# A change to a kernel

A Trainium2 kernel in Tile. Each change is traced through the code before it is run; then its result is given, and at the end why.

## The inputs

From the reference program:

~~~python
D_MODEL = 1024
BATCH = 1
SEQ = 512
DEPTH = 1
CHUNK = 64
D_MIX = D_MODEL
D_A = D_MIX // 2
D_B = D_MIX - D_A
H_A = 8
DH_A = D_A // H_A
H_B = 8
DH_B = D_B // H_B
SGU_BLOCK = 128
Q_BLOCK = 128
D_FF = 2816
N_SUB = 3
OFF_Z_A = 0
OFF_Q = 2 * D_A
OFF_K = OFF_Q + D_B
OFF_V = OFF_K + D_B
OFF_F = OFF_V + D_B
N_IN = OFF_F + H_B
EPS = 1e-6
NEG_INF = -1e30
kernel_name = 'hybrid_sgu_fox_macaron_block'
_first_inputs = setup_inputs
_narrow_inputs = setup_inputs
_drawn_inputs = setup_inputs
def setup_inputs(seed: int = 0) -> dict:
    key = jax.random.key(seed)
    ks = jax.random.split(key, 20)
    f32 = jnp.float32
    n = lambda k, shape, s: jax.random.normal(k, shape, f32) * s
    return {
        'x': n(ks[0], (BATCH, SEQ, D_MODEL), 1.0),
        'c': n(ks[1], (BATCH, D_MODEL), 1.0),
        'w_ada': n(ks[2], (DEPTH, D_MODEL, N_SUB * 3 * D_MODEL), 0.1 * D_MODEL ** -0.5),
        'b_ada': n(ks[3], (DEPTH, N_SUB * 3 * D_MODEL), 0.01),
        'norm_pre_g': 1.0 + n(ks[4], (DEPTH, N_SUB, D_MODEL), 0.02),
        'norm_post_g': 1.0 + n(ks[5], (DEPTH, N_SUB, D_MODEL), 0.02),
        'ffn_w_gate': n(ks[6], (DEPTH, 2, D_MODEL, D_FF), D_MODEL ** -0.5),
        'ffn_w_up': n(ks[7], (DEPTH, 2, D_MODEL, D_FF), D_MODEL ** -0.5),
        'ffn_w_down': n(ks[8], (DEPTH, 2, D_FF, D_MODEL), D_FF ** -0.5),
        'w_in': n(ks[9], (DEPTH, D_MODEL, N_IN), D_MODEL ** -0.5),
        'sgu_ln_g': 1.0 + n(ks[10], (DEPTH, D_A), 0.02),
        'sgu_ln_b': n(ks[11], (DEPTH, D_A), 0.02),
        'sgu_w': n(ks[12], (DEPTH, H_A, SGU_BLOCK, SGU_BLOCK), SGU_BLOCK ** -0.5),
        'sgu_b': 1.0 + n(ks[13], (DEPTH, H_A, SGU_BLOCK), 0.02),
        'fox_b_f': 2.0 + n(ks[14], (DEPTH, H_B), 0.5),
        'gnorm_a_g': 1.0 + n(ks[15], (DEPTH, D_A), 0.02),
        'gnorm_b_g': 1.0 + n(ks[16], (DEPTH, D_B), 0.02),
        'w_out': n(ks[17], (DEPTH, D_MIX, D_MODEL), D_MIX ** -0.5),
    }
def setup_inputs(seed=0):
    import zlib
    import numpy as np
    out = dict(_first_inputs(seed))
    spreads = {}
    factors = {'norm_post_g': 2.973,
     'sgu_ln_g': 8.0,
     'sgu_ln_b': 8.0,
     'sgu_b': 7.465,
     'gnorm_a_g': 5.815,
     'gnorm_b_g': 5.674}
    for name, (base, spread) in spreads.items():
        noise = np.random.default_rng([zlib.crc32(name.encode()), seed]).standard_normal(out[name].shape)
        drawn = base * np.exp(spread * noise) if base else spread * noise
        out[name] = __import__('jax').numpy.asarray(drawn.astype(out[name].dtype))
    for name, factor in factors.items():
        out[name] = (out[name] * factor).astype(out[name].dtype)
    return out
def setup_inputs(seed=0):
    out = dict(_narrow_inputs(seed))
    wider = {'sgu_ln_g': 6.95, 'sgu_ln_b': 6.8, 'sgu_b': 6.5, 'gnorm_a_g': 4.9, 'gnorm_b_g': 4.91}
    for name, times in wider.items():
        mean = out[name].mean()
        out[name] = (mean + times * (out[name] - mean)).astype(out[name].dtype)
    return out
def setup_inputs(seed=0):
    import zlib
    import numpy as np
    out = dict(_drawn_inputs(seed))
    spreads = {}
    factors = {}
    for name, (base, spread) in spreads.items():
        noise = np.random.default_rng([zlib.crc32(name.encode()), seed]).standard_normal(out[name].shape)
        drawn = base * np.exp(spread * noise) if base else spread * noise
        out[name] = __import__('jax').numpy.asarray(drawn.astype(out[name].dtype))
    for name, factor in factors.items():
        out[name] = (out[name] * factor).astype(out[name].dtype)
    return out
~~~

## The kernel

This version passes the check below.

~~~python
from contextlib import ExitStack
import numpy as np
import concourse.bass as bass
import concourse.tile as tile
from concourse import mybir
from concourse._compat import with_exitstack
F32 = mybir.dt.float32
F32R = mybir.dt.float32r
BF16 = mybir.dt.bfloat16
I32 = mybir.dt.int32
AF = mybir.ActivationFunctionType
ALU = mybir.AluOpType
AX = mybir.AxisListType
P = 128
D = 1024
KT = D // P
T = 512
TT = T // P
HT = T // 2
FF = 2816
NF = FF // P
GROUPS = (range(0, 7), range(7, 14), range(14, 22))
NH = 8
DH = 64
NVF = NH * (DH + 1)
EPS = 1e-6
AHEAD = 2
LAG = 3
MM = 1 / 2400
FILL = (1.5, 1.7, 1.5, 1.4)
NDVE = 4
FIRST_K = {
    0: [(0, (0, 1))],
    1: [(0, (1, 2))],
    2: [(0, (2, 3))],
    3: [(0, (3, 4)), (1, (0, 4))],
    4: [(0, (4, 5)), (1, (4, 5))],
    5: [(0, (5, 6)), (1, (5, 6)), (2, (0, 6))],
    6: [(0, (6, 7)), (1, (6, 7)), (2, (6, 7))],
    7: [(0, (7, 8)), (1, (7, 8)), (2, (7, 8))],
}
WSLOT = 1040
GSLOT = 1024
HALVES = (slice(0, HT), slice(HT, T))
ALL = slice(0, T)
C_GPRE, C_GPOST, C_BADA, C_C, C_GA, C_GB, C_BS = 0, 24, 48, 120, 128, 132, 136
NCOL = 144
@with_exitstack
def kernel_body(ctx: ExitStack, tc: tile.TileContext, a: dict, out: bass.AP):
    nc = tc.nc
    PSUM = bass.MemoryType.PSUM
    cst = ctx.enter_context(tc.tile_pool(name="cst", bufs=1))
    xp = ctx.enter_context(tc.tile_pool(name="xp", bufs=4))
    hp_ = ctx.enter_context(tc.tile_pool(name="hp", bufs=8))
    yp_ = ctx.enter_context(tc.tile_pool(name="yp", bufs=4))
    wp = ctx.enter_context(tc.tile_pool(name="wp", bufs=8))
    rp = ctx.enter_context(tc.tile_pool(name="rp", bufs=2))
    t2p = ctx.enter_context(tc.tile_pool(name="t2p", bufs=4))
    c1p = ctx.enter_context(tc.tile_pool(name="c1p", bufs=1))
    smp = ctx.enter_context(tc.tile_pool(name="smp", bufs=2))
    ps_mm = ctx.enter_context(tc.tile_pool(name="ps_mm", bufs=6, space=PSUM))
    ps_ax = ctx.enter_context(tc.tile_pool(name="ps_ax", bufs=2, space=PSUM))
    def xtile(shape, dt, name):
        return xp.tile(shape, dt, tag="x", name=name)
    def htile(shape, dt, name):
        return hp_.tile(shape, dt, tag="h", name=name)
    def ytl(shape, dt, name):
        return yp_.tile(shape, dt, tag="y", name=name)
    def wtile(shape, dt, name):
        return wp.tile(shape, dt, tag="w", name=name)
    def t2(name, dt=F32):
        return t2p.tile([P, T], dt, tag="t2", name=name)
    def c1(name, dt=F32):
        return c1p.tile([P, HT], dt, tag="c1", name=name, bufs=5)
    def psmm(name):
        return ps_mm.tile([P, T], F32, tag="mm", name=name)
    def psax(name):
        return ps_ax.tile([P, T], F32, tag="ax", name=name)
    cols = cst.tile([P, NCOL], F32, name="cols")
    nc.sync.dma_start(cols, a["cols"])
    k128 = cst.tile([P, 3 * P], F32, name="k128")
    nc.sync.dma_start(k128, a["k128"])
    ident, fold, ones_d = (k128[:, i * P : (i + 1) * P] for i in range(3))
    eps_col = cst.tile([P, 1], F32, name="eps_col")
    nc.vector.memset(eps_col, EPS)
    x = []
    for k in range(KT):
        xk = cst.tile([P, T], F32, name=f"x{k}", tag=f"x{k}")
        nc.sync.dma_start(xk, a["xT"][:, k, :])
        x.append(xk)
    one_col = cst.tile([P, 1], F32, name="one_col")
    nc.vector.memset(one_col, 1.0)
    side = []
    def beside(gen):
        th = [gen, 0.0]
        side.append(th)
        return th
    def tick(us):
        for th in list(side):
            th[1] += us
            while th[1] > 0:
                step = next(th[0], None)
                if step is None:
                    side.remove(th)
                    break
                th[1] -= step
    def finish_side(th):
        for _ in th[0]:
            pass
        if th in side:
            side.remove(th)
    loads = []
    def expect(src, width):
        loads.append((src, width))
    arrived = []
    def load_next():
        if loads:
            src, width = loads.pop(0)
            raw = rp.tile([P, 2 * WSLOT], F32, tag="raw", name="raw")
            nc.sync.dma_start(raw[:, :width], src)
            arrived.append(raw)
    class Pair:
        def __init__(self, n):
            self.n, self.raw, self.u, self.done = n, arrived.pop(0), [None, None], 0
        def hi(self, j, alloc=None):
            w = [P, 2, WSLOT] if alloc is None else [P, 2, D]
            self.u[j] = (alloc or wtile)(w, F32R, "wu")
            nc.scalar.copy(self.u[j][:, 0, : self.n], self.raw[:, j * self.n : (j + 1) * self.n])
        def lo(self, j, eng=None):
            u, n = self.u[j], self.n
            (eng or nc.vector).tensor_sub(u[:, 1, :n], self.raw[:, j * n : (j + 1) * n], u[:, 0, :n].bitcast(F32))
            self.done += 1
            if self.done == 2:
                load_next()
    def pair(n, eng=None, alloc=None):
        p = Pair(n)
        for j in range(2):
            p.hi(j, alloc)
            p.lo(j, eng)
        return p.u
    def mm3(ps, lh, ll, rh, rl, start, stop):
        nc.tensor.matmul(ps, lhsT=lh, rhs=rh, start=start, stop=False)
        nc.tensor.matmul(ps, lhsT=lh, rhs=rl, start=False, stop=False)
        nc.tensor.matmul(ps, lhsT=ll, rhs=rh, start=False, stop=stop)
        return 3 * ps.shape[-1] * MM
    def rsqrt_col(dst, ms, shape, tag, scale=1.0):
        m, w, q, r = (smp.tile(shape, F32, tag=f"{tag}{i}", name=f"rs{i}") for i in range(4))
        nc.vector.tensor_scalar(m, ms, scale, EPS, op0=ALU.mult, op1=ALU.add)
        nc.vector.tensor_scalar(w.bitcast(I32), m.bitcast(I32), -0.5, float(0x5F3759DF), op0=ALU.mult, op1=ALU.add)
        nc.vector.tensor_mul(q, w, w)
        nc.vector.tensor_mul(q, q, m)
        nc.vector.tensor_scalar(r, q, 0.37551878, -1.2521337, op0=ALU.mult, op1=ALU.add)
        nc.vector.tensor_mul(q, q, r)
        nc.vector.scalar_tensor_tensor(w, q, 1.8766152, w, op0=ALU.add, op1=ALU.mult)
        nc.vector.scalar_tensor_tensor(q, w, -0.5, w, op0=ALU.mult, op1=ALU.mult)
        nc.vector.tensor_mul(q, q, m)
        nc.vector.scalar_tensor_tensor(dst, q, 1.5, w, op0=ALU.add, op1=ALU.mult)
    def rsqrt_row(ms, scale=1.0, gap=()):
        r = c1p.tile([P, HT], F32, tag="rstd", name="rstd", bufs=2)
        w, q = c1("rsw"), c1("rsq")
        nc.scalar.activation(w, ms, AF.Abs_reciprocal_sqrt, bias=eps_col, scale=scale)
        for g in gap:
            g()
        nc.vector.scalar_tensor_tensor(q, w, -0.5 * scale, w, op0=ALU.mult, op1=ALU.mult)
        nc.vector.scalar_tensor_tensor(q, ms, EPS / scale, q, op0=ALU.add, op1=ALU.mult)
        nc.vector.scalar_tensor_tensor(r, q, 1.5, w, op0=ALU.add, op1=ALU.mult)
        return r
    class SumSq:
        def __init__(self):
            self.acc = c1p.tile([P, HT], F32, tag="ssum", name="ssum", bufs=2)
            self.first = True
        def add(self, src):
            if self.first:
                nc.scalar.activation(self.acc, src, AF.Square)
                self.first = False
            else:
                sq = c1("sq")
                nc.scalar.activation(sq, src, AF.Square)
                nc.gpsimd.tensor_add(self.acc, self.acc, sq)
    sc = cst.tile([P, KT], F32, name="sc")
    nc.scalar.activation(sc, cols[:, C_C : C_C + KT], AF.Silu)
    mod = cst.tile([P, 9 * KT], F32, name="mod")
    G1 = [cst.tile([P, KT], F32, name=f"G1_{i}") for i in range(3)]
    G2 = [cst.tile([P, KT], F32, name=f"G2_{i}") for i in range(3)]
    def mod_load(kt):
        raws = []
        for i in range(2):
            raw = htile([P, 2, KT // 2, P], F32, "mraw0")
            src = a["w_ada"][0:2, kt, :, i * D // 2 : (i + 1) * D // 2]
            nc.sync.dma_start(raw, src.rearrange("j p (k n) -> p j k n", n=P))
            raws.append(raw)
        return raws
    def mod_first(kt, raws):
        work = ytl([P, 4, 2, P], F32, "mwork")
        acc = work[:, 0]
        for k in range(KT):
            src, by = raws[k // 4][:, :, k % 4, :], sc[:, k : k + 1]
            if k == 0:
                nc.vector.tensor_scalar(acc, src, by, None, op0=ALU.mult)
            elif k < NDVE:
                nc.vector.scalar_tensor_tensor(acc, src, by, acc, op0=ALU.mult, op1=ALU.add)
            else:
                pr = work[:, 1 + (k - NDVE) % 3]
                nc.scalar.activation(pr, src, AF.Copy, scale=by)
                if k > NDVE:
                    nc.gpsimd.tensor_add(pr, pr, work[:, 1 + (k - NDVE - 1) % 3])
                if k == KT - 1:
                    nc.gpsimd.tensor_add(acc, acc, pr)
        return acc
    def mod_sum(kt, acc):
        ps = psax("ps_mod")
        for j in range(2):
            nc.tensor.matmul(ps[:, j : j + 1], lhsT=acc[:, j], rhs=one_col, start=True, stop=True)
        for j in range(2):
            m = j * KT + kt
            nc.vector.tensor_add(mod[:, m : m + 1], ps[:, j : j + 1], cols[:, C_BADA + m : C_BADA + m + 1])
        mod_scale(0, slice(kt, kt + 1))
    red = {}
    def mod_load_late(j, kt, spare):
        raw = htile([P, D], F32, "mrawh") if spare else rp.tile([P, D], F32, tag="mraw", name="mraw", bufs=1)
        nc.sync.dma_start(raw, a["w_ada"][j, kt])
        return j, kt, raw
    def mod_late(j, kt, raw):
        rv = raw.rearrange("p (k n) -> p k n", k=KT)
        acc = c1p.tile([P, P], F32, tag="macc", name="macc", bufs=2)
        nc.vector.tensor_scalar(acc, rv[:, 0, :], sc[:, 0:1], None, op0=ALU.mult)
        for k in range(1, KT):
            nc.vector.scalar_tensor_tensor(acc, rv[:, k, :], sc[:, k : k + 1], acc, op0=ALU.mult, op1=ALU.add)
        tr = c1p.tile([P, P], F32, tag="mtr", name="mtr", bufs=1)
        nc.vector.transpose(tr, acc)
        if kt == 0:
            red[j] = smp.tile([P, 4 * KT], F32, tag="mred", name="mred")
        nc.vector.reduce_sum(red[j][:, 4 * kt : 4 * kt + 4], tr.rearrange("p (b r) -> p b r", r=32), axis=AX.X)
    def mod_fold(j):
        ps = psax("ps_mod")
        nc.tensor.matmul(ps[:, : 4 * KT], lhsT=fold, rhs=red[j], start=True, stop=True)
        for b in range(4):
            q = slice(32 * b, 32 * b + 32)
            src = ps[q, : 4 * KT].rearrange("p (t b) -> p t b", b=4)[:, :, b]
            nc.vector.tensor_add(mod[q, j * KT : (j + 1) * KT], src, cols[q, C_BADA + j * KT : C_BADA + (j + 1) * KT])
        if j % 3 == 2:
            mod_gate(j // 3)
        elif j % 3 == 1:
            mod_scale(j // 3, slice(0, KT))
    def mod_scale(i, ks):
        j = (3 * i + 1) * KT
        nc.vector.scalar_tensor_tensor(
            G1[i][:, ks], mod[:, j + ks.start : j + ks.stop], 1.0, cols[:, C_GPRE + i * KT + ks.start : C_GPRE + i * KT + ks.stop],
            op0=ALU.add, op1=ALU.mult)
    def mod_gate(i):
        j = (3 * i + 2) * KT
        nc.vector.scalar_tensor_tensor(
            G2[i], mod[:, j : j + KT], 1.0, cols[:, C_GPOST + i * KT : C_GPOST + (i + 1) * KT], op0=ALU.add, op1=ALU.mult)
        if i != 1:
            nc.vector.tensor_scalar(G2[i], G2[i], 0.5, None, op0=ALU.mult)
    xm = [None] * KT
    def shift(i, k):
        return mod[:, 3 * i * KT + k : 3 * i * KT + k + 1]
    def row_rstd(ssum, scale=1.0, gap=()):
        ps = psax("ps_stat")
        nc.tensor.matmul(ps[:, :HT], lhsT=ones_d, rhs=ssum, start=True, stop=True)
        return rsqrt_row(ps[:, :HT], scale, gap)
    def finish(i, cs, ysl, ss, gaps=((), ())):
        yield 1.0
        r = row_rstd(ss.acc, 1.0, gaps[0])
        yield 2.0
        ss2 = SumSq()
        z = [None] * KT
        for k in range(KT + 1):
            if k < KT:
                z[k] = c1("z")
                nc.vector.scalar_tensor_tensor(z[k], ysl(k, cs), G2[i][:, k : k + 1], r, op0=ALU.mult, op1=ALU.mult)
            if k:
                xs = x[k - 1][:, cs]
                nc.vector.tensor_add(xs, xs, z[k - 1])
                ss2.add(xs)
                yield 0.85
        yield 1.0
        r = row_rstd(ss2.acc, 1.0, gaps[1])
        yield 1.6
        yield from modulate(i + 1, cs, r)
    def modulate(i, cs, rstd):
        t = [None] * KT
        for k in range(KT + 2):
            if k < KT:
                if cs.start == 0 and k % 2 == 0:
                    xmt = xtile([P, 2, 2, T], F32R, f"xm{k}")
                    xm[k], xm[k + 1] = xmt[:, 0], xmt[:, 1]
                t[k] = c1("xt")
                nc.vector.scalar_tensor_tensor(t[k], x[k][:, cs], G1[i][:, k : k + 1], rstd, op0=ALU.mult, op1=ALU.mult)
                nc.scalar.activation(xm[k][:, 0, cs], t[k], AF.Identity, bias=shift(i, k))
            if k >= 2:
                nc.vector.scalar_tensor_tensor(xm[k - 2][:, 1, cs], t[k - 2], shift(i, k - 2),
                                               xm[k - 2][:, 0, cs].bitcast(F32), op0=ALU.add, op1=ALU.subtract)
                yield 0.9
    def finish_last(cs, ysl, ss):
        yield 1.0
        r = row_rstd(ss.acc)
        yield 2.0
        z = [None] * KT
        for k in range(KT + 1):
            if k < KT:
                z[k] = c1("z")
                nc.vector.scalar_tensor_tensor(z[k], ysl(k, cs), G2[2][:, k : k + 1], r, op0=ALU.mult, op1=ALU.mult)
            if k:
                xs = x[k - 1][:, cs]
                nc.vector.tensor_add(xs, xs, z[k - 1])
                nc.sync.dma_start(out[:, k - 1, cs], xs)
                yield 0.8
    def ffn(s, i, nskew, begun, units, behind, hook, half_done):
        h = [None] * NF
        ytile = {}
        def ysl(m, cs):
            return ytile[m // 2][:, m % 2, cs]
        def gate_up(f, cs):
            n = cs.stop - cs.start
            if f in begun:
                pg, pu = begun.pop(f)
            else:
                pg, pu = psmm("pg"), psmm("pu")
                for ps, u in zip((pg, pu), units[f]):
                    for k in range(KT):
                        c = slice(k * P, (k + 1) * P)
                        w = mm3(ps[:, :n], u[:, 0, c], u[:, 1, c], xm[k][:, 0, cs], xm[k][:, 1, cs], k == 0, k == KT - 1)
                        if k % 4 == 3:
                            tick(4 * w)
            if h[f] is None:
                h[f] = htile([P, 2, T], F32R, f"h{f}")
            sg = t2("sg")[:, :n]
            nc.scalar.activation(sg, pg[:, :n], AF.Silu)
            nc.vector.tensor_mul(sg, sg, pu[:, :n])
            nc.scalar.copy(h[f][:, 0, cs], sg)
            nc.vector.tensor_sub(h[f][:, 1, cs], sg, h[f][:, 0, cs].bitcast(F32))
        order = [o for o in ffn_order() if o[0] not in units]
        def ahead():
            if order:
                key, n = order.pop(0)
                units[key] = pair(n)
        if begun:
            ahead()
        for g, fs in enumerate(GROUPS):
            fs = list(fs)
            sk = fs[:nskew] if g == 0 else []
            for cs in HALVES if sk else ():
                for f in sk:
                    gate_up(f, cs)
                    if cs.start:
                        units.pop(f)
                        ahead()
                    else:
                        hook(f)
                if cs.start == 0:
                    finish_side(behind)
            for f in fs[len(sk):]:
                gate_up(f, ALL)
                units.pop(f)
                ahead()
                between(2 if g < 2 else 1, g < 2)
            nk = len(fs)
            final = g == len(GROUPS) - 1
            for cs in HALVES if final else (ALL,):
                n = cs.stop - cs.start
                ss = SumSq() if final else None
                for m in range(KT):
                    u = units[g, m // 2 * 2][m % 2]
                    ps = psmm("pd")
                    for kk, f in enumerate(fs):
                        c = slice(kk * P, (kk + 1) * P)
                        w = mm3(ps[:, :n], u[:, 0, c], u[:, 1, c], h[f][:, 0, cs], h[f][:, 1, cs], kk == 0, kk == nk - 1)
                        if kk % 4 == 3:
                            tick(4 * w)
                    if g == 0:
                        if m % 2 == 0:
                            ytile[m // 2] = ytl([P, 2, T], F32, f"y{m // 2}")
                        nc.scalar.copy(ysl(m, cs), ps)
                    else:
                        nc.vector.tensor_add(ysl(m, cs), ysl(m, cs), ps[:, :n])
                    if final:
                        ss.add(ysl(m, cs))
                        if cs.start and hook and i == 0:
                            hook(m)
                    else:
                        if m % 2 == 1:
                            ahead()
                        between(1, g == 0 or m < KT - 1)
                if final:
                    half_done(cs, ysl, ss)
    def ffn_order():
        for g, fs in enumerate(GROUPS):
            for f in fs:
                yield f, D
            for m in range(0, KT, 2):
                yield (g, m), len(fs) * P
    def expect_ffn(s):
        for key, n in ffn_order():
            expect(a["wgu"][s, key] if isinstance(key, int) else a[f"wd{key[0]}"][s, key[1] // 2], 2 * n)
    expect_ffn(0)
    for i in range(2):
        expect(a["wvf"][i], 4 * NVF)
    for j in range(2):
        for i in range(2):
            expect(a["wz"][j, i], 4 * T)
    expect(a["wqk"][0], 2 * D)
    expect(a["wsT"], NH * P)
    expect(a["trisel"], T + NH)
    for hp in range(1, NH // 2):
        expect(a["wqk"][hp], 2 * D)
    for j in range(2):
        for i in range(2):
            expect(a["wo"][j, i], 4 * T)
    expect_ffn(1)
    ctx.enter_context(tc.manual_schedule())
    m0 = []
    for k in range(4):
        m0.append(mod_load(k))
        if k in (0, 2):
            load_next()
    first = {}
    ss0 = t2("ss0")
    for k in range(KT):
        sq = ss0 if k == 0 else t2("sq0")
        nc.scalar.activation(sq, x[k], AF.Square)
        if k:
            nc.vector.tensor_add(ss0, ss0, sq)
    ps0 = psax("ps_stat")
    nc.tensor.matmul(ps0, lhsT=ones_d, rhs=ss0, start=True, stop=True)
    acc0 = {0: mod_first(0, m0[0])}
    rs0 = [rsqrt_row(ps0[:, cs]) for cs in HALVES]
    pend = {}
    def first_matmuls(k):
        for f, (k0, k1) in FIRST_K[k]:
            if f not in pend:
                pend[f] = psmm("pg"), psmm("pu")
            for kk in range(k0, k1):
                for ps, u in zip(pend[f], first[f]):
                    c = slice(kk * P, (kk + 1) * P)
                    mm3(ps, u[:, 0, c], u[:, 1, c], xm[kk][:, 0, :], xm[kk][:, 1, :], kk == 0, kk == KT - 1)
    for k in range(KT):
        if k % 4 == 0:
            xr = wtile([P, 4, T], F32, "xr")
        for r, cs in zip(rs0, HALVES):
            nc.vector.tensor_mul(xr[:, k % 4, cs], x[k][:, cs], r)
        if k in (0, 3, 5):
            f = len(first)
            first[f] = pair(D, nc.gpsimd if f == 2 else None)
        if k + 4 < KT:
            m0.append(mod_load(k + 4))
        if k + 1 < KT:
            acc0[k + 1] = mod_first(k + 1, m0[k + 1])
        mod_sum(k, acc0[k])
        if k % 2 == 0:
            xmt = xtile([P, 2, 2, T], F32R, f"xm{k}")
        xm[k] = xmt[:, k % 2]
        g = G1[0][:, k : k + 1]
        t = t2("xt0")
        nc.scalar.activation(xm[k][:, 0, :], xr[:, k % 4, :], AF.Identity, scale=g, bias=shift(0, k))
        nc.scalar.activation(t, xr[:, k % 4, :], AF.Identity, scale=g, bias=shift(0, k))
        nc.vector.tensor_sub(xm[k][:, 1, :], t, xm[k][:, 0, :].bitcast(F32))
        if k:
            first_matmuls(k - 1)
    first_matmuls(KT - 1)
    late = [(j, kt) for j in (2, 4, 3, 5, 7, 6, 8) for kt in range(KT)]
    held, folds = [], []
    def between(n, spare=False):
        while folds and folds[0][1] >= LAG:
            mod_fold(folds.pop(0)[0])
        for f in folds:
            f[1] += 1
        for i in range(n):
            if late and not held:
                held.append(mod_load_late(*late.pop(0), False))
            if held:
                j, kt, raw = held.pop(0)
                mod_late(j, kt, raw)
                if kt == KT - 1:
                    folds.append([j, 0])
        while late and len(held) < 1 + spare:
            held.append(mod_load_late(*late.pop(0), len(held) == 1))
    pv = [None] * 4
    def mix_hi(j):
        if j % 2 == 0:
            pv[j // 2] = Pair(2 * NVF if j < 4 else 2 * T)
        pv[j // 2].hi(j % 2)
    def mix_lo(j, eng=None):
        pv[j // 2].lo(j % 2, eng)
    def first_hook(m):
        if m < 4:
            mix_hi(m)
        elif m < 6:
            mix_lo(m - 2, nc.gpsimd)
        else:
            mix_hi(m - 2)
    chain = []
    def first_half_done(cs, ysl, ss):
        if cs.start == 0:
            gaps = (), (lambda: mix_lo(0), lambda: mix_lo(1))
        else:
            gaps = (lambda: mix_lo(4),), (lambda: mix_lo(5),)
        chain.append(beside(finish(0, cs, ysl, ss, gaps)))
    ffn(0, 0, 0, pend, {f: None for f in pend}, None, first_hook, first_half_done)
    kb16 = cst.tile([P, 2 * P], BF16, name="kb16")
    nc.sync.dma_start(kb16, a["kb16"])
    id16, msk16 = kb16[:, 0:P], kb16[:, P : 2 * P]
    fb = cst.tile([P, NH], F32, name="fb")
    nc.sync.dma_start(fb, a["rows"][0:1, 2 * T : 2 * T + NH].partition_broadcast(P))
    vaug = [None] * TT
    flog = cst.tile([P, TT, NH], F32, name="flog")
    vt, ut = [None] * 2, [None] * 2
    def vsl(tt):
        return vt[tt // 2][:, tt % 2, :]
    def usl(tt):
        return ut[tt // 2][:, tt % 2, :]
    def do_vf(tt, wvf):
        ts_ = slice(tt * P, (tt + 1) * P)
        hw = NVF // 2
        vaug[tt] = htile([P, NH, 2 * DH], F32R, f"va{tt}")
        for hf in range(2):
            ps = psmm("pvf")
            for k in range(KT):
                w = wvf[k // 2]
                o = (k % 2) * NVF + hf * hw
                c = slice(o, o + hw)
                t = mm3(ps[:, :hw], xm[k][:, 0, ts_], xm[k][:, 1, ts_], w[:, 0, c], w[:, 1, c], k == 0, k == KT - 1)
                if k % 4 == 3:
                    tick(4 * t)
            src = ps[:, :hw].rearrange("p (h e) -> p h e", e=DH + 1)
            for par in range(2):
                dst = vaug[tt][:, 4 * hf + par : 4 * hf + 4 : 2, :]
                hi, lo = (dst[:, :, 0:DH], dst[:, :, DH:]) if par == 0 else (dst[:, :, DH:], dst[:, :, 0:DH])
                sv = src[:, par::2, 0:DH]
                nc.scalar.copy(hi, sv)
                nc.vector.tensor_sub(lo, sv, hi.bitcast(F32))
            nc.vector.tensor_add(flog[:, tt, 4 * hf : 4 * hf + 4], src[:, :, DH], fb[:, 4 * hf : 4 * hf + 4])
    def zmm(wz, tt):
        ps = psmm("pz")
        ts_ = slice(tt * P, (tt + 1) * P)
        for k in range(KT):
            w = wz[k // 2]
            c = slice((k % 2) * T, (k % 2 + 1) * T)
            t = mm3(ps, xm[k][:, 0, ts_], xm[k][:, 1, ts_], w[:, 0, c], w[:, 1, c], k == 0, k == KT - 1)
            if k % 2 == 1:
                tick(2 * t)
        return ps
    def do_zu(tt, wz):
        ps = zmm(wz, tt)
        if tt % 2 == 0:
            ut[tt // 2] = htile([P, 2, T], F32, f"u{tt // 2}")
        nc.scalar.activation(usl(tt), ps, AF.Gelu_apprx_tanh)
    def spread(n, done, us):
        p = Pair(n)
        done.extend([p.u])
        for j in range(2):
            p.hi(j)
            p.lo(j)
            yield us
    finish_side(chain[0])
    mix_hi(6)
    mix_hi(7)
    mix_lo(6, nc.gpsimd)
    mix_lo(7, nc.gpsimd)
    wvf = pv[0].u + pv[1].u
    wzu = pv[2].u + pv[3].u
    for tt in (0, 1):
        do_vf(tt, wvf)
    for tt in (0, 1):
        do_zu(tt, wzu)
    finish_side(chain[1])
    for tt in (2, 3):
        do_vf(tt, wvf)
    lnr = ytl([P, 2, T], F32, "lnr")
    nc.sync.dma_start(lnr[:, 0, :], a["rows"][0:1, 0:T].partition_broadcast(P))
    nc.sync.dma_start(lnr[:, 1, :], a["rows"][0:1, T : 2 * T].partition_broadcast(P))
    got = []
    def zv_weights():
        for i in range(2):
            yield from spread(2 * T, got, 2.3)
    th = beside(zv_weights())
    for tt in (2, 3):
        do_zu(tt, wzu)
    finish_side(th)
    wzv = got[0] + got[1]
    wsh = ytl([P, NH, P], F32R, "wsh")
    wsl = ytl([P, NH, P], F32R, "wsl")
    tri = t2("tri", F32R)
    sel = cst.tile([P, NH], F32R, name="sel")
    wqk = {}
    def mixer_weights():
        yield 2.0
        p = Pair(D)
        wqk[0] = p.u
        for j in range(2):
            p.hi(j)
            p.lo(j)
            yield 2.5
        wsr = arrived.pop(0)
        wsv = wsr[:, : NH * P].rearrange("p (h i) -> p h i", h=NH)
        nc.gpsimd.memset(wsv[64:128, :, 0:64], 0.0)
        nc.scalar.copy(wsh, wsv)
        nc.gpsimd.tensor_sub(wsl, wsv, wsh.bitcast(F32))
        load_next()
        yield 5.0
        traw = arrived.pop(0)
        nc.scalar.copy(tri, traw[:, 0:T])
        nc.scalar.copy(sel, traw[:, T : T + NH])
        load_next()
        yield 0.1
    vsplit = []
    def norm_v(j):
        if not vsplit:
            vsplit.extend(wtile([P, TT, T], F32R, n) for n in ("vh", "vl"))
        vh, vl = vsplit
        r = smp.tile([P, 2], F32, tag="vr", name="vr")
        rsqrt_col(r, ag[j][:, :, 1], [P, 2], "vrs")
        yield 2.0
        for i in range(2):
            v = vsl(2 * j + i)
            nc.vector.tensor_scalar(v, v, ag[j][:, i, 0:1], r[:, i : i + 1], op0=ALU.subtract, op1=ALU.mult)
            nc.gpsimd.tensor_mul(v, v, lnr[:, 0, :])
            nc.gpsimd.tensor_add(v, v, lnr[:, 1, :])
        yield 3.0
        for i in range(2):
            v, tt = vsl(2 * j + i), 2 * j + i
            nc.scalar.copy(vh[:, tt, :], v)
            nc.vector.tensor_sub(vl[:, tt, :], v, vh[:, tt, :].bitcast(F32))
            yield 2.6
    thw = beside(mixer_weights())
    ag, norms = [None] * 2, []
    for tt in range(TT):
        ps = zmm(wzv, tt)
        if tt % 2 == 0:
            vt[tt // 2] = htile([P, 2, T], F32, f"vt{tt // 2}")
            ag[tt // 2] = smp.tile([P, 2, 2], F32, tag="ag", name="ag")
        nc.scalar.activation(vsl(tt), ps, AF.Gelu_apprx_tanh)
        st = smp.tile([P, 6], F32, tag="bn", name="bn")
        nc.vector.bn_stats(st, vsl(tt))
        nc.vector.bn_aggr(ag[tt // 2][:, tt % 2, :], st)
        if tt % 2 == 1:
            norms.append(beside(norm_v(tt // 2)))
    finish_side(thw)
    cum = cst.tile([P, T], F32R, name="cum")
    def gates():
        fv = flog.rearrange("p t h -> p (t h)")
        fab = smp.tile([P, TT * NH], F32, tag="fab", name="fab", bufs=1)
        nc.vector.scalar_tensor_tensor(fab, fv, -1.0, fv, op0=ALU.mult, op1=ALU.max)
        nc.scalar.activation(fab, fab, AF.Exp, scale=-1.0)
        nc.scalar.activation(fab, fab, AF.Ln, bias=one_col)
        yield 3.0
        nc.vector.scalar_tensor_tensor(fv, fv, 0.0, fab, op0=ALU.min, op1=ALU.subtract)
        lf = smp.tile([P, TT, 2, NH], F32R, tag="lf", name="lf", bufs=1)
        nc.scalar.copy(lf[:, :, 0, :], flog)
        nc.vector.tensor_sub(lf[:, :, 1, :], flog, lf[:, :, 0, :].bitcast(F32))
        nc.gpsimd.memset(cum.bitcast(F32), 0.0)
        yield 3.0
        psc = psax("psc")
        for tt in range(TT):
            nc.tensor.matmul(psc[0 : 2 * NH, tt * P :], lhsT=lf[:, tt].rearrange("p a h -> p (a h)"),
                             rhs=tri[:, : T - tt * P], start=tt == 0, stop=tt == TT - 1)
        nc.scalar.copy(cum[0:16], psc[0:16])
        nc.vector.tensor_sub(cum[32:48], psc[0:16], cum[0:16].bitcast(F32))
        yield 0.1
    qk = []
    wo = {}
    def project_qk(hp):
        d = wtile([P, 2, 2, T], F32R, f"qk{hp}")
        qk.append((d[:, 0], d[:, 1]))
        last = hp == NH // 2 - 1
        for i, scale in enumerate((0.125, 1.0)):
            w = wqk[hp][i]
            ps = psmm("pqk")
            for k in range(KT):
                c = slice(k * P, (k + 1) * P)
                t = mm3(ps, w[:, 0, c], w[:, 1, c], xm[k][:, 0, :], xm[k][:, 1, :], k == 0, k == KT - 1)
                if last and i == 1 and k % 2 == 1:
                    if k % 4 == 1:
                        p = Pair(D)
                        wo[0, k // 4] = p.u
                    p.hi(k // 2 % 2, xtile)
                    p.lo(k // 2 % 2, nc.gpsimd)
                yield t
            nc.scalar.activation(d[:, i, 0, :], ps, AF.Copy, scale=scale)
            nc.vector.scalar_tensor_tensor(d[:, i, 1, :], ps, scale, d[:, i, 0, :].bitcast(F32), op0=ALU.mult, op1=ALU.subtract)
        if hp + 1 < NH // 2:
            wqk[hp + 1] = pair(D, nc.gpsimd)
    def scores(h, qb):
        q, k_ = qk[h // 2]
        rows = slice(h % 2 * DH, (h % 2 + 1) * DH)
        nk = (qb + 1) * P
        n = max(nk, 2 * P)
        qs = slice(qb * P, (qb + 1) * P)
        ps = psmm("ps_s")
        t = mm3(ps[:, :n], q[rows, 0, qs], q[rows, 1, qs], k_[rows, 0, :n], k_[rows, 1, :n], True, False)
        nc.tensor.matmul(ps[:, :n], lhsT=sel[:, h : h + 1].broadcast_to([P, P]), rhs=cum[:, :n], start=False, stop=False)
        nc.tensor.matmul(ps[:, qs], lhsT=id16, rhs=msk16, start=False, stop=True)
        nmx = smp.tile([P, 1], F32, tag="nmx", name="nmx", bufs=4)
        nc.vector.tensor_reduce(nmx, ps[:, :nk], axis=AX.X, op=ALU.max, negate=True)
        p = t2("p")
        den = smp.tile([P, 1], F32, tag="den", name="den", bufs=4)
        nc.scalar.activation(p[:, :nk], ps[:, :nk], AF.Exp, bias=nmx, accum_out=den)
        tick(t * 4 / 3)
        return p, den
    def normalise(qb, p, den):
        nk = (qb + 1) * P
        nc.vector.reciprocal(den, den)
        nc.vector.tensor_scalar(p[:, :nk], p[:, :nk], den, None, op0=ALU.mult)
    COLS = [{}, {}]
    for c in range(2):
        for kb in range(2 * c + 2):
            for qb in range(max(kb, 2 * c), 2 * c + 2):
                COLS[c][kb, qb] = len(COLS[c])
    pt = {}
    def transpose_p(h, qb, p):
        c = qb // 2
        nb = len(COLS[c])
        if c == 0:
            if (h // 2, 0) not in pt:
                pt[h // 2, 0] = wtile([P, 2, 2, nb, P], F32R, "pta")
            t = pt[h // 2, 0][:, h % 2]
        else:
            if (h, 1) not in pt:
                pt[h, 1] = wtile([P, 2, nb, P], F32R, "ptb")
            t = pt[h, 1]
        ps = psax("ps_t")
        for kb in range(qb + 1):
            ks = slice(kb * P, (kb + 1) * P)
            nc.tensor.transpose(ps[:, ks], p[:, ks], ident)
        first_col = COLS[c][0, qb]
        pv_ = ps[:, : (qb + 1) * P].rearrange("p (b q) -> p b q", q=P)
        runs = [(0, qb + 1)] if qb % 2 == 0 else [(0, qb), (qb, qb + 1)]
        for b0, b1 in runs:
            c0 = COLS[c][b0, qb]
            cols_ = slice(c0, c0 + 2 * (b1 - b0) - 1, 2)
            nc.scalar.copy(t[:, 0, cols_, :], pv_[:, b0:b1, :])
            nc.vector.tensor_sub(t[:, 1, cols_, :], pv_[:, b0:b1, :], t[:, 0, cols_, :].bitcast(F32))
        tick((qb + 1) * 0.107)
    ypt = [None] * 2
    ssb = [None, None]
    def ypl(hp):
        return ypt[hp // 2][:, hp % 2, :]
    def values(hp, c):
        cs = HALVES[c]
        if hp % 2 == 0 and c == 0:
            ypt[hp // 2] = ytl([P, 2, T], F32, f"yp{hp // 2}")
        for h in (2 * hp, 2 * hp + 1):
            t = pt[hp, 0][:, h % 2] if c == 0 else pt[h, 1]
            rows = slice(h % 2 * DH, (h % 2 + 1) * DH)
            other = slice((1 - h % 2) * DH, (2 - h % 2) * DH)
            ps = psmm("ps_y")
            for kb in range(2 * c + 2):
                q0 = max(kb, 2 * c)
                c0, n = COLS[c][kb, q0], 2 * c + 2 - q0
                for j in range(2):
                    nc.tensor.matmul(ps[:, (q0 - 2 * c) * P : HT], lhsT=vaug[kb][:, h, :], rhs=t[:, j, c0 : c0 + n, :],
                                     start=kb == 0 and j == 0, stop=kb == 2 * c + 1 and j == 1)
            yo = c1("yo")
            nc.scalar.copy(yo[rows], ps[other, :HT])
            nc.vector.tensor_add(ypl(hp)[rows, cs], ps[rows, :HT], yo[rows])
        tick((2 * c + 1.5) * 0.43)
        if hp == 0:
            ssb[c] = c1p.tile([P, HT], F32, tag="ssum", name="ssb", bufs=2)
            nc.scalar.activation(ssb[c], ypl(hp)[:, cs], AF.Square)
        else:
            sq = c1("sqb")
            nc.scalar.activation(sq, ypl(hp)[:, cs], AF.Square)
            (nc.gpsimd if hp < NH // 2 - 1 else nc.vector).tensor_add(ssb[c], ssb[c], sq)
    ya = []
    ra = smp.tile([P, TT], F32, tag="ra", name="ra", bufs=1)
    def spatial():
        vh, vl = vsplit
        for h in range(NH):
            hs = slice(h * DH, (h + 1) * DH)
            ps = psmm("pgt")
            t = mm3(ps[:, :HT], wsh[:, h, :], wsl[:, h, :], vh[:, :, hs], vl[:, :, hs], True, True)
            for j in range(2):
                uv = ut[j][:, :, hs]
                g = ps[:, j * P : (j + 1) * P].rearrange("p (n c) -> p n c", n=2)
                nc.vector.scalar_tensor_tensor(uv, g, cols[:, C_BS + h : C_BS + h + 1], uv, op0=ALU.add, op1=ALU.mult)
            yield t
    def spatial_norm():
        sa = smp.tile([P, TT], F32, tag="sa", name="sa", bufs=1)
        for tt in range(TT):
            nc.scalar.activation(t2("sqa"), usl(tt), AF.Square, accum_out=sa[:, tt : tt + 1])
            yield 1.5
        rsqrt_col(ra, sa, [P, TT], "ars", 1.0 / 512)
        yield 2.5
        for tt in range(TT):
            nc.vector.tensor_scalar(usl(tt), usl(tt), ra[:, tt : tt + 1], None, op0=ALU.mult)
            yield 1.5
    def spatial_turn():
        finish_side(thn)
        for ct in range(4):
            ps = psmm("pyt")
            for tt in range(TT):
                nc.tensor.transpose(ps[:, tt * P : (tt + 1) * P], usl(tt)[:, ct * P : (ct + 1) * P], ident)
            y_ = htile([P, 2, T], F32R, f"ya{ct}")
            gcol = cols[:, C_GA + ct : C_GA + ct + 1]
            nc.scalar.activation(y_[:, 0, :], ps, AF.Identity, scale=gcol)
            nc.vector.scalar_tensor_tensor(y_[:, 1, :], ps, gcol, y_[:, 0, :].bitcast(F32), op0=ALU.mult, op1=ALU.subtract)
            ya.append(y_)
            yield 0.43
    yt = [[None] * 2, [None] * 2]
    yb = [None] * 2
    def ysl2(m, cs):
        return yt[0 if cs.start == 0 else 1][m // 4][:, m % 4, :]
    def out_mm(ps, m, j, c, start, stop):
        w = wo[j, m // 4][m % 4 // 2]
        for k in range(4):
            o = slice((m % 2) * T + k * P, (m % 2) * T + (k + 1) * P)
            s = ya[k][:, :, HALVES[c]] if j == 0 else yb[c][k]
            t = mm3(ps, w[:, 0, o], w[:, 1, o], s[:, 0], s[:, 1], start and k == 0, stop and k == 3)
        return 4 * t
    def out_first(ss):
        for m in range(KT):
            if m % 2 == 0:
                ps = ps_mm.tile([P, 2, HT], F32, tag="mm", name="po")
            t = out_mm(ps[:, m % 2], m, 0, 0, True, True)
            if m % 4 == 0:
                yt[0][m // 4] = ytl([P, 4, HT], F32, f"ya{m // 4}")
            if m % 2 == 1:
                nc.scalar.copy(yt[0][m // 4][:, m % 4 - 1 : m % 4 + 1, :], ps)
            yield t
        finish_side(chain[2])
        for m in range(KT):
            ps = psmm("po")
            t = out_mm(ps[:, :HT], m, 1, 0, True, True)
            nc.vector.tensor_add(ysl2(m, HALVES[0]), ysl2(m, HALVES[0]), ps[:, :HT])
            ss.add(ysl2(m, HALVES[0]))
            yield t
    def norm_b(c):
        cs = HALVES[c]
        if c == 0:
            d = wtile([P, NH // 2, 2, HT], F32R, "yba")
            yb[c] = [d[:, hp] for hp in range(NH // 2)]
        else:
            ds = [htile([P, 2, 2, HT], F32R, "ybb") for _ in range(2)]
            yb[c] = [ds[hp // 2][:, hp % 2] for hp in range(NH // 2)]
        yield 0.8
        r = row_rstd(ssb[c], 2.0)
        yield 2.0
        for hp in range(NH // 2):
            t = c1("ybt")
            nc.vector.scalar_tensor_tensor(t, ypl(hp)[:, cs], cols[:, C_GB + hp : C_GB + hp + 1], r, op0=ALU.mult, op1=ALU.mult)
            nc.scalar.copy(yb[c][hp][:, 0], t)
            nc.vector.tensor_sub(yb[c][hp][:, 1], t, yb[c][hp][:, 0].bitcast(F32))
            yield 1.0
    def wo_weights():
        for i in range(2):
            p = Pair(D)
            wo[1, i] = p.u
            for j in range(2):
                p.hi(j)
                p.lo(j, nc.gpsimd)
                yield 3.0
    th = beside(gates())
    for t in project_qk(0):
        tick(t)
    finish_side(th)
    for n in norms:
        finish_side(n)
    for t in spatial():
        tick(t)
    thn = beside(spatial_norm())
    fill, owed = iter(()), 0.0
    def run_fill(us):
        nonlocal owed
        owed += us
        while owed > 0:
            t = next(fill, None)
            if t is None:
                owed = 0.0
                break
            tick(t)
            owed -= t
    def chained(*gens):
        for g in gens:
            yield from g
    order = []
    for hp in range(NH // 2):
        order += [(2 * hp + e, 2 * c + b) for c in range(2) for b in range(2) for e in range(2)]
    done = {}
    sso = SumSq()
    for i in range(len(order) + AHEAD):
        if i < len(order):
            h, qb = order[i]
            if i % 8 == 0:
                for t in fill:
                    tick(t)
                hp = h // 2
                if hp == 0:
                    fill, share = project_qk(1), FILL[0]
                elif hp == 1:
                    fill, share = chained(project_qk(2), spatial_turn()), FILL[1]
                elif hp == 2:
                    fill, share = project_qk(3), FILL[2]
                else:
                    fill, share = out_first(sso), FILL[3]
                    beside(wo_weights())
            p, den = scores(h, qb)
            run_fill(share / 2)
            normalise(qb, p, den)
            done[i] = h, qb, p
        if i >= AHEAD:
            h, qb, p = done.pop(i - AHEAD)
            transpose_p(h, qb, p)
            run_fill(share / 2)
            if h % 2 == 1 and qb % 2 == 1:
                values(h // 2, qb // 2)
                if h == NH - 1:
                    chain.append(beside(norm_b(qb // 2)))
    for t in fill:
        tick(t)
    nxt = []
    def next_pair():
        nxt.append(Pair(D))
    def half_gaps(f, j):
        return (lambda: nxt[f].lo(j),)
    th = beside(finish(1, HALVES[0], ysl2, sso))
    next_pair()
    for j in range(2):
        nxt[0].hi(j)
        nxt[0].lo(j, nc.gpsimd)
    next_pair()
    po = []
    for m in range(KT):
        if m % 2 == 0:
            po.append(ps_mm.tile([P, 2, HT], F32, tag="mm", name="po"))
        tick(out_mm(po[m // 2][:, m % 2], m, 0, 1, m % 2 == 0, False))
        if m in (1, 3):
            nxt[1].hi(m // 2)
        if m == 5:
            nxt[1].lo(0, nc.gpsimd)
    finish_side(chain[3])
    ss = SumSq()
    for m in range(KT):
        t = out_mm(po[m // 2][:, m % 2], m, 1, 1, False, m % 2 == 1)
        tick(t)
        if m % 4 == 0:
            yt[1][m // 4] = ytl([P, 4, HT], F32, f"yb{m // 4}")
        if m % 2 == 1:
            nc.scalar.copy(yt[1][m // 4][:, m % 4 - 1 : m % 4 + 1, :], po[m // 2])
            for e in (m - 1, m):
                ss.add(ysl2(e, HALVES[1]))
        if m == 1:
            nxt[1].lo(1, nc.gpsimd)
        if m == 3:
            next_pair()
        if m in (3, 5):
            nxt[2].hi(m // 2 - 1)
    finish_side(th)
    last = beside(finish(1, HALVES[1], ysl2, ss, (half_gaps(2, 0), half_gaps(2, 1))))
    def second_hook(f):
        if f == 0:
            next_pair()
            units2[3] = nxt[3].u
            for j in range(2):
                nxt[3].hi(j)
                nxt[3].lo(j, nc.gpsimd)
    units2 = {f: p.u for f, p in enumerate(nxt)}
    units2[3] = None
    def second_half_done(cs, ysl, ss):
        th = beside(finish_last(cs, ysl, ss))
        if cs.start:
            finish_side(th)
    ffn(1, 2, 4, {}, units2, last, second_hook, second_half_done)
def _layout(inp):
    f = np.ascontiguousarray
    g = {k: np.asarray(v) for k, v in inp.items()}
    o = {}
    o["xT"] = f(g["x"][0].T.reshape(KT, P, T).transpose(1, 0, 2))
    col = np.empty((P, NCOL), np.float32)
    col[:, C_GPRE : C_GPRE + 24] = g["norm_pre_g"][0].reshape(24, P).T
    col[:, C_GPOST : C_GPOST + 24] = g["norm_post_g"][0].reshape(24, P).T
    col[:, C_BADA : C_BADA + 72] = g["b_ada"][0].reshape(72, P).T
    col[:, C_C : C_C + 8] = g["c"][0].reshape(8, P).T
    col[:, C_GA : C_GA + 4] = g["gnorm_a_g"][0].reshape(4, P).T
    col[:, C_GB : C_GB + 4] = g["gnorm_b_g"][0].reshape(4, P).T
    col[:, C_BS : C_BS + 8] = g["sgu_b"][0].T
    o["cols"] = col
    o["w_ada"] = f(g["w_ada"][0].reshape(KT, P, 9, KT, P).transpose(2, 3, 1, 0, 4).reshape(9, KT, P, D))
    wg = g["ffn_w_gate"][0].reshape(2, KT, P, NF, P).transpose(0, 3, 2, 1, 4).reshape(2, NF, P, D)
    wu = g["ffn_w_up"][0].reshape(2, KT, P, NF, P).transpose(0, 3, 2, 1, 4).reshape(2, NF, P, D)
    o["wgu"] = np.concatenate([wg, wu], axis=-1)
    wd = g["ffn_w_down"][0].reshape(2, NF, P, 4, 2, P)
    for i, fs in enumerate(GROUPS):
        o[f"wd{i}"] = f(wd[:, fs.start : fs.stop].transpose(0, 3, 2, 4, 1, 5).reshape(2, 4, P, 2 * len(fs) * P))
    w = g["w_in"][0]
    wz = w[:, :D].reshape(2, 4, P, 2, T)
    o["wz"] = f(wz.transpose(3, 0, 2, 1, 4).reshape(2, 2, P, 4 * T))
    wqk = w[:, D : 2 * D].reshape(KT, P, 2, 4, P)
    o["wqk"] = f(wqk.transpose(3, 1, 2, 0, 4).reshape(4, P, 2 * D))
    wv = w[:, 2 * D : 2 * D + 512].reshape(D, NH, DH)
    wf = w[:, 2 * D + 512 :].reshape(D, NH, 1)
    wvf = np.concatenate([wv, wf], axis=2).reshape(2, 4, P, NVF)
    o["wvf"] = f(wvf.transpose(0, 2, 1, 3).reshape(2, P, 4 * NVF))
    wo = g["w_out"][0].reshape(2, 4, P, 2, 4, P)
    o["wo"] = f(wo.transpose(0, 3, 2, 4, 1, 5).reshape(2, 2, P, 4 * T))
    o["wsT"] = f(g["sgu_w"][0].transpose(2, 0, 1).reshape(P, NH * P))
    o["rows"] = np.concatenate([g["sgu_ln_g"][0], g["sgu_ln_b"][0], g["fox_b_f"][0]])[None, :]
    return o
def _constants():
    import ml_dtypes
    k128 = np.zeros((P, 3 * P), np.float32)
    i = np.arange(P)
    k128[:, :P] = np.eye(P)
    k128[:, P : 2 * P] = i[:, None] % 32 == i[None, :] % 32
    k128[:, 2 * P : 3 * P] = 1.0 / D
    trisel = np.zeros((P, T + NH), np.float32)
    trisel[:, :T] = i[:, None] <= np.arange(T)[None, :]
    for h in range(NH):
        for r in (h, 8 + h, 32 + h, 40 + h):
            trisel[r, T + h] = -1.0
    kb16 = np.zeros((P, 2 * P), ml_dtypes.bfloat16)
    kb16[:, :P] = np.eye(P)
    kb16[:, P:] = np.where(i[None, :] > i[:, None], -1e30, 0.0)
    return {"k128": k128, "trisel": trisel, "kb16": kb16}
def kernel(**inputs):
    import concourse.bacc as bacc
    from concourse.bass_utils import run_bass_kernel_spmd
    nc = bacc.Bacc("TRN2", target_bir_lowering=False, num_devices=1)
    arrays = {**_layout(inputs), **_constants()}
    aps = {
        n: nc.dram_tensor(n, v.shape, mybir.dt.from_np(v.dtype), kind="ExternalInput").ap() for n, v in arrays.items()
    }
    out = nc.dram_tensor("outT", (P, KT, T), F32, kind="ExternalOutput").ap()
    with tile.TileContext(nc) as tc:
        kernel_body(tc, aps, out)
    r = run_bass_kernel_spmd(nc, [arrays], core_ids=[0])
    o = r.results[0]["outT"]
    return np.ascontiguousarray(o.transpose(1, 0, 2).reshape(D, T).T)[None]
~~~

## The check

Each version is built for the chip and then run in the instruction-level simulator with its race detector on. The run must end, and the outputs must be finite and agree with the reference within bounds. A version can fail by a data race, a semaphore race, a deadlock, NaN or inf, wrong values, a read of memory that it has not written, or a refusal by the build. The simulator fills memory that was never written with NaN and refuses most reads of bytes that still belong to an earlier tile. Tile gives a tile its slot at its first write; tiles of one tag take their slots in the order in which the code first writes them, while other ready work may be reordered; a deadlock over slots is found when the kernel is built.

## Change 1, to the kernel above

~~~diff
--- before.py
+++ after.py
@@ -225,9 +225,12 @@
         acc = c1p.tile([P, P], F32, tag="macc", name="macc", bufs=2)
         nc.vector.tensor_scalar(acc, rv[:, 0, :], sc[:, 0:1], None, op0=ALU.mult)
         for k in range(1, KT):
+            yield 1
             nc.vector.scalar_tensor_tensor(acc, rv[:, k, :], sc[:, k : k + 1], acc, op0=ALU.mult, op1=ALU.add)
-        tr = c1p.tile([P, P], F32, tag="mtr", name="mtr", bufs=1)
+        yield 1
+        tr = c1p.tile([P, P], F32, tag="mtr", name="mtr", bufs=2)
         nc.vector.transpose(tr, acc)
+        yield 1
         if kt == 0:
             red[j] = smp.tile([P, 4 * KT], F32, tag="mred", name="mred")
         nc.vector.reduce_sum(red[j][:, 4 * kt : 4 * kt + 4], tr.rearrange("p (b r) -> p b r", r=32), axis=AX.X)
@@ -312,7 +315,7 @@
         ytile = {}
         def ysl(m, cs):
             return ytile[m // 2][:, m % 2, cs]
-        def gate_up(f, cs):
+        def gate_up(f, cs, mods=lambda: None):
             n = cs.stop - cs.start
             if f in begun:
                 pg, pu = begun.pop(f)
@@ -330,6 +333,7 @@
             nc.scalar.activation(sg, pg[:, :n], AF.Silu)
             nc.vector.tensor_mul(sg, sg, pu[:, :n])
             nc.scalar.copy(h[f][:, 0, cs], sg)
+            mods()
             nc.vector.tensor_sub(h[f][:, 1, cs], sg, h[f][:, 0, cs].bitcast(F32))
         order = [o for o in ffn_order() if o[0] not in units]
         def ahead():
@@ -352,10 +356,12 @@
                 if cs.start == 0:
                     finish_side(behind)
             for f in fs[len(sk):]:
-                gate_up(f, ALL)
+                last = f == fs[-1]
+                gate_up(f, ALL, (lambda: None) if last else (lambda: between(2 if g < 2 else 1, g < 2)))
                 units.pop(f)
                 ahead()
-                between(2 if g < 2 else 1, g < 2)
+                if last:
+                    between(2 if g < 2 else 1, g < 2)
             nk = len(fs)
             final = g == len(GROUPS) - 1
             for cs in HALVES if final else (ALL,):
@@ -382,7 +388,7 @@
                     else:
                         if m % 2 == 1:
                             ahead()
-                        between(1, g == 0 or m < KT - 1)
+                            between(2, g == 0 or m < KT - 1)
                 if final:
                     half_done(cs, ysl, ss)
     def ffn_order():
@@ -466,14 +472,13 @@
             mod_fold(folds.pop(0)[0])
         for f in folds:
             f[1] += 1
-        for i in range(n):
-            if late and not held:
-                held.append(mod_load_late(*late.pop(0), False))
-            if held:
-                j, kt, raw = held.pop(0)
-                mod_late(j, kt, raw)
-                if kt == KT - 1:
-                    folds.append([j, 0])
+        if n and late and not held:
+            held.append(mod_load_late(*late.pop(0), False))
+        now, held[:n] = held[:n], []
+        gens = [mod_late(*t) for t in now]
+        while any([next(g, 0) for g in gens]):
+            pass
+        folds.extend([j, 0] for j, kt, raw in now if kt == KT - 1)
         while late and len(held) < 1 + spare:
             held.append(mod_load_late(*late.pop(0), len(held) == 1))
     pv = [None] * 4
~~~

### Trace

1. The diff, hunk by hunk.
- `mod_late` becomes a generator with `yield 1` between its Vector steps. Tag "mtr" goes from 1 to 2 bufs.
- `gate_up` gains `mods`, called between the hi copy of `h[f]` and its lo subtraction.
- In the gate/up loop `between(...)` moves inside `gate_up`, except for the last f of a group.
- In the down loop `between(1, ...)` at every m becomes `between(2, ...)` at odd m only.
- `between` loads at most one tile if `held` is empty, takes `held[:n]`, runs those generators in lockstep, then appends folds and reloads. Touched: tags "mraw" (1 buf), "h" (8), "macc" (2), "mtr" (2), "mred" (2), the `ax` PSUM banks of `mod_fold`, and `mod`.

2. Does the generator run to its end for every tile? `while any([next(g, 0) for g in gens])` builds a full list, so each generator advances each round. Each yields 7 + 1 + 1 = 9 ones, then returns, and `next` gives 0. With two generators both finish in the tenth round; with none, `any([])` is False. `mod_late` has no other caller, so no body is left unrun.

3. Does the lockstep respect slots? Two `acc` tiles are live against bufs=2, and two `tr` tiles against bufs=2. The next pair's `acc` is first written after the code of the previous pair is complete. For a pair kt=0, kt=1, the kt=0 generator resumes first, so `red[j]` exists before kt=1 writes its slice. The extra "mtr" buffer costs 512 bytes per partition.

4. Tiles in "h". With n=2 and `held` = [mraw, htile], both are consumed, then `held` refills with one "mraw" and one "h". In groups 0 and 1 that gives 7 `h[f]` plus 1 spare, at most 8 slots. At g=1, m=7 the spare flag is `g == 0 or m < KT - 1` = False, so only "mraw" is refilled and group 2 can use 8 `h` tiles. The previous form could hold two "h" spares, so pressure falls here.

5. The moved call inside `gate_up`: `mods()` writes "macc", "mtr", `red`, `mod` and G columns, not `h[f]` or `sg`. The lo subtraction still reads `sg` and `h[f][:, 0, cs]`, both written above it. The fold matmul uses the "ax" pool, apart from pg and pu in "mm". The lambdas are called in the same trip, so g is current. Operands of the mod instructions are unchanged.

6. The amount of work done per call: does the new counting still finish each j in time? `late` holds 7 × 8 = 56 entries in the order j = 2, 4, 3, 5, 7, 6, 8. Thus j=6 occupies indices 40 to 47 and j=8 occupies 48 to 55.
- f=0: `held` is empty, one load, `held[:2]` has one entry, so the count is 1. Formerly the loop reloaded inside itself and gave 2.
- f=1..6: two each, count 13.
- group 0 down, m=1,3,5,7: two each, count 21.
- f=7..13: count 35.
- group 1 down: 37, 39, 41, 43; m=7 leaves one entry held.
- group 2 has `between(1, False)`: f=14 gives 44, f=15 45, f=16 46, f=17 47, f=18 48.
Index 47, which is (6, 7), is therefore processed at f=18. Formerly the counts were 14, 22, 36, 44, and index 47 came at f=17.

7. When is j=6 folded? `between` begins with `while folds and folds[0][1] >= LAG`, LAG = 3, then adds 1 to each entry, and appends the new entry afterwards with 0.
- f=18 appends [6, 0].
- f=19: test 0, becomes 1.
- f=20: test 1, becomes 2.
- f=21 (the last, called after `ahead()`): test 2, fails, becomes 3.
No call follows in this ffn: the final group's down branch runs `ss.add`, `hook`, and skips the `else` with `between`. In the former code [6, 0] came at f=17, reached 3 at f=20, and was folded at f=21, with no call to spare.

8. Does anything fold it before its use? `mod_fold` is called only in `between`, and `between` only in `ffn`. The mixer section contains no call. The next calls come in `ffn(1, 2, 4, ...)`, whose group 0 first runs the skewed f=0..3 without `between`, and reaches it at f=4.

9. Who reads `mod` for j=6? `shift(2, k)` is `mod[:, 6 * KT + k]`, columns 48 to 55. `finish(1, HALVES[0], ysl2, sso)` ends in `modulate(2, cs, r)`, which issues `nc.scalar.activation(xm[k][:, 0, cs], t[k], AF.Identity, bias=shift(i, k))` and the Vector op with `shift(i, k - 2)`. `finish_side(th)` drains it before `ffn(1, ...)` starts, and `finish_side(behind)` drains the second half before f=4. The only writer of these columns, `nc.vector.tensor_add(mod[q, j * KT : ...])` with j=6, stands later in the code. Tile orders the accesses as a read before a later write, so nothing supplies a value first. `mod` comes from the bufs=1 pool `cst` and has no memset.

10. Remaining j values.
- j=7, index 39, is done at group 1, m=5; it ages at m=7, f=14, f=15 and folds at f=16, so `G1[2]` is present.
- j=3 and j=5 fold at f=12 and at group 1, m=5, before the mixer; j=2 and j=4 fold earlier.
- j=8 has 3 entries done and 5 left; ffn 1 processes and folds them before `finish_last`.
- "mred" slots: `red[8]` starts at f=19, after `red[7]` is freed at f=16, beside `red[6]`. Two slots suffice, so no slot cycle appears.

11. Weighing. Bookkeeping, slots and operands hold, but the first call handles one tile instead of two. That pushes the end of j=6 one call later, and the lag of 3 then carries its fold past the last call of ffn 0. Every schedule reads columns 48 to 55 of `mod` before any write. The forecast is a read of never-written memory in `modulate(2, ...)`; the NaN in those bytes would be its visible form, ranked second as a label.

Verdict before the run: it reads memory that it has not written, or goes out of bounds (chance of passing: 3 in 100).

### Result

The version read memory that it had not written, or went out of bounds.

~~~text
RuntimeError: Attempt to read data for sbuf tensor mod_114 (id: 19) accessed memory that's uninitialized
~~~

## Trying a fix

Steps 6 to 9 found this: `mod_114` is `mod`, whose j=6 columns 48 to 55 were still unwritten when `modulate(2, ...)` read them. The repair must restore the second tile of the first `between(2, ...)`, so that the last j=6 tile returns to f=17.

~~~diff
--- before.py
+++ after.py
@@ -473,6 +473,6 @@
         for f in folds:
             f[1] += 1
-        if n and late and not held:
-            held.append(mod_load_late(*late.pop(0), False))
+        while late and len(held) < n:
+            held.append(mod_load_late(*late.pop(0), len(held) == 1))
         now, held[:n] = held[:n], []
         gens = [mod_late(*t) for t in now]
~~~

The counts become 14, 22, 36 and 44; f=17 makes 48, so j=6 folds at f=21. The added loads use one "h" slot each: at f=0 beside one `h` tile, and at f=4 of the second ffn beside five. Neither exceeds eight. Pairs start at even kt, and each "mred" tile is folded before its slot returns. The remaining risk is a fault hidden later in the run. Chance of passing: 93 in 100.

The patched version passed the check.

The run confirms that the patch cures the fault: j=6 is folded before its reader. It was not run on a chip. The try's "must restore the second tile" is too strong: draining `folds` after ffn 0 and before the mixer's `finish` would also do. No part of the change is given up, but two calls take one "h" tile more. The fold again falls in the last call, with none to spare.

## Why change 1 failed

The deciding rule is in the code: `between` is the only caller of `mod_fold`, so a fold needs enough calls after its j is complete, and it must stand before the first reader. Before the change the inner loop reloaded an empty `held` within the same call, so the first call also finished two entries. That protected `shift(2, k)`, though without a call to spare.

By the code a chip would also use values that are not the shift, so the output would be wrong (not run).

The trace in hindsight. The forecast was right. Steps 6 to 9 decided it, and their counts and the other fold times in step 10 recount correctly.

Step 3's example, "a pair kt=0, kt=1", never arises in the failing version. In ffn 0 the first entry runs alone and each pair after it starts at an odd index, so a kt=0 in a pair is second, beside kt=7 of the previous j; entry 48, kt=0 of j=8, runs alone, and the pairs of ffn 1 hold only kt=4 to 7. Its conclusion stands. In the patched version pairs do start at even kt, so the example arises there.

The message settles that `mod` is read unwritten; it does not print the columns. That the restored count is enough to pass bears out the fold times.

To carry over. When a change alters how many items a background helper handles per call, recount the calls up to the last one, including any lag in calls, and check that the final result is written before its first reader.
